# A change to a kernel

A Trainium2 kernel in raw Bass. Each change is traced through the code before it is run; then its result is given, and at the end why.

## The inputs

From the reference program:

~~~python
D_MODEL = 2048
BATCH = 1
SEQ = 256
DEPTH = 1
HEAD_DIM = 128
ATTN_Q_HEADS = 8
ATTN_KV_HEADS = 2
ATTN_GROUP = ATTN_Q_HEADS // ATTN_KV_HEADS
WINDOW = 128
ATTN_BLOCK = 128
ROPE_THETA = 10000.0
RET_HEADS = 8
RET_QK_DIM = 128
RET_V_DIM = 256
RET_CHUNK = 128
PEER_HEADS = 8
PEER_N_KEYS = 128
PEER_N_EXPERTS = PEER_N_KEYS * PEER_N_KEYS
PEER_TOPK = 16
PEER_KEY_DIM = 256
PEER_HALF_DIM = PEER_KEY_DIM // 2
PEER_TOKEN_BLOCK = 128
NORM_EPS = 1e-6
ATTN_Q_W = ATTN_Q_HEADS * HEAD_DIM
ATTN_KV_W = ATTN_KV_HEADS * HEAD_DIM
RET_QK_W = RET_HEADS * RET_QK_DIM
RET_V_W = RET_HEADS * RET_V_DIM
IN_WIDTHS = (ATTN_Q_W, ATTN_KV_W, ATTN_KV_W, RET_QK_W, RET_QK_W, RET_V_W, RET_V_W, D_MODEL, D_MODEL)
IN_WIDTH = ATTN_Q_W + 2 * ATTN_KV_W + 2 * RET_QK_W + 2 * RET_V_W + 2 * D_MODEL
D_MIX = D_MODEL
ATT_HEADS = (D_MIX // 2) // HEAD_DIM
D_ATT = ATT_HEADS * HEAD_DIM
D_RNN = D_MIX - D_ATT
RNN_BLOCKS = 8
RNN_BLOCK = D_RNN // RNN_BLOCKS
CONV_WIDTH = 4
LRU_C = 8.0
def setup_inputs(seed=0):
    out = dict(first_inputs(seed))
    for name, value in second_inputs(seed + 1).items():
        if name != "x":
            out[name + "_2"] = value
    return out
def setup_inputs(seed=0):
    import zlib
    import numpy as np
    out = dict(_drawn_inputs(seed))
    spreads = {}
    factors = {'attn_sinks': 3.276,
     'mix_norm_2': 3.021,
     'b_forget_2': 3.424,
     'q_norm_2': 8.0,
     'k_norm_2': 4.865,
     'b_rec_gate_2': 21.521,
     'b_in_gate_2': 8.0,
     'ple_norm_2': 64.0,
     'ffn_norm_2': 6.499}
    for name, (base, spread) in spreads.items():
        noise = np.random.default_rng([zlib.crc32(name.encode()), seed]).standard_normal(out[name].shape)
        drawn = base * np.exp(spread * noise) if base else spread * noise
        out[name] = __import__('jax').numpy.asarray(drawn.astype(out[name].dtype))
    for name, factor in factors.items():
        out[name] = (out[name] * factor).astype(out[name].dtype)
    return out
~~~

## The kernel

This version passes the check below. Parts that the changes do not touch are left out, as marked.

~~~python
import concourse.bass as bass
from concourse import mybir
from contextlib import ExitStack
P = 128
D = 2048
T2 = 2
KC = D // P
CH = 512
SLOTS = 4
UNIT = 4096
HEADS = 8
HD = 128
# ... lines 13 to 24 left out
QA, KA, VA, QR, KR, VR, GR, P1W = 0, 1024, 1280, 1536, 2560, 3584, 5632, 7680
GATE_A, GATE_R = P1W, P1W + D
Q2, K2, V2, RN2, P2W = 0, 1024, 2048, 3072, 4096
W2_F, W2_RX, W2_RG = 3072, 3080, 4104
UA, UB, UC, UD, UE, UF, UG = 0, 30, 58, 66, 74, 94, 102
QCA, QCB, QCC, QCD, QCE, QCF, QCH = 0, 15, 23, 27, 31, 41, 45
CREDITS = 4
CONST_AT = {}
CONST_W = 0
# ... lines 34 to 42 left out
    after = {6: [("tr", QA, QA, 512)], 7: [("tr", QA + 512, QA + 512, 512)], 8: [("tr", KA, KA, 256)],
             9: [("S", 0)], 10: [("T", 0), ("V", 0), ("S", 1)], 11: [("T", 1), ("V", 1), ("S", 2)],
             12: [("T", 2), ("V", 2), ("S", 3)], 13: [("T", 3), ("V", 3)],
             15: [("tr", QR, QR, 512)], 16: [("tr", QR + 512, QR + 512, 512)],
             17: [("tr", KR, KR, 512)], 18: [("tr", KR + 512, KR + 512, 512)],
             3: [("rope", 0)], 5: [("rope", 1)], 14: [("rope", 2), ("rope", 3)],
# ... lines 49 to 67 left out
def two_blocks(nc, A, consts, out):
    f32, u32 = mybir.dt.float32, mybir.dt.uint32
    ALU, ACT, AX = mybir.AluOpType, mybir.ActivationFunctionType, mybir.AxisListType.X
    AFTER1, AFTER2 = steps_of_first_block(), steps_of_second_block()
    ds = bass.ds
    ctx = ExitStack()
    with ctx:
        def sb(name, shape, dt=f32):
            return ctx.enter_context(nc.sbuf_tensor(name, shape, dt))
        def sem(name):
            return ctx.enter_context(nc.semaphore(name))
        H = sb("H", [P, T2, D])
        XT = sb("XT", [P, T2, D])
        XS = sb("XS", [P, T2, D])
        W = sb("W", [P, SLOTS, UNIT])
        big = sb("big", [P, 19456])
        C = sb("C", [P, CONST_W])
        gains_raw = big[:, 0:256].rearrange("p (a n) -> p a n", a=2)
        GT = sb("GT", [P, 144])
        WR = sb("WR", [P, KC, 36])
# ... lines 88 to 93 stand in the diff
            return C[:, CONST_AT[name][0]:CONST_AT[name][1]]
        ident = const("ident")
        eps, iota = const("eps"), const("iota64")
# ... lines 97 to 103 left out
        P1 = big[:, 0:2 * P1W].rearrange("p (t n) -> p t n", t=2)
        KDEC = big[:, 15360:16384].rearrange("p (h d) -> p h d", h=8)
        IN = big[:, 18432:18944].rearrange("p (b t c) -> p b t c", b=2, t=2)
        KV = big[:, 18944:19456].rearrange("p (b e) -> p b e", b=2)
        QT = big[:, 0:4096].rearrange("p (t n) -> p t n", t=2)
        KT = big[:, 4096:6144].rearrange("p (b n) -> p b n", b=16)
        KEYS = big[:, 6144:8192].rearrange("p (b d) -> p b d", b=16)
        S = big[:, 8192:12288].rearrange("p (t b n) -> p t b n", t=2, b=16)
        HN = big[:, 12288:16384].rearrange("p (t n) -> p t n", t=2)
        GROW = big[:, 16384:18432]
# ... lines 114 to 120 left out
        DIAG = big[:, 18944:19456].rearrange("p (b s) -> p b s", b=4)
        PF = big[:, 18432:18944].rearrange("p (a h b) -> p a h b", a=4, h=8)
        P2 = big[:, 0:2 * P2W].rearrange("p (t n) -> p t n", t=2)
# ... lines 124 to 134 left out
        CT = small[:, 384:640]
# ... lines 136 to 139 left out
        XTE = XS[:, :, :].rearrange("p b (k s) -> p b k s", k=KC)
        PACK_W = PACKED + CAP
        XPA = XT[:, :, :].rearrange("p t n -> p (t n)")[:, 0:7 * PACK_W].rearrange("p (k s) -> p k s", k=7)
        XPB = big[:, 0:9 * PACK_W].rearrange("p (k s) -> p k s", k=9)
        PIN = big[:, 5184:5696].rearrange("p (t n) -> p t n", t=2)
        PINT = big[:, 5696:6208].rearrange("p (t n) -> p t n", t=2)
# ... lines 146 to 152 left out
        SELP = big[:, 8256:9280].rearrange("p (t s) -> p t s", t=2)
        iota512 = big[:, 9280:9792]
        PICK = big[:, 10304:10368].rearrange("p (t e) -> p t e", t=2)
# ... lines 156 to 168 left out
        PLACE = big[:, 10944:10948].rearrange("p (q t) -> p q t", q=2)
        WD = big[:, 11264:19456].rearrange("p (e f n) -> p e f n", e=2, f=2)
        WUP = big[:, 11264:15360].rearrange("p (k n) -> p k n", k=2)
        ss, rms, rstd = small[:, 0:2], small[:, 2:4], small[:, 4:6]
        mx, nmx, rs, es, rden = (small[:, 8 + 4 * j:12 + 4 * j] for j in range(5))
        STATS = small[:, 32:128].rearrange("p (g s) -> p g s", g=16)
        MV = small[:, 128:160].rearrange("p (g s) -> p g s", g=16)
# ... lines 176 to 187 left out
        RL = small[:, 32:112].rearrange("p (t e) -> p t e", t=2)
# ... lines 189 to 195 left out
        bank = [ctx.enter_context(nc.psum_tensor(f"bank{i}", [P, CH], f32)) for i in range(8)]
        w_loaded = [sem(f"w_loaded{s}") for s in range(SLOTS)]
        w_used = sem("w_used")
        set_free = sem("set_free")
        x_loaded, c_loaded, g_loaded = sem("x_loaded"), sem("c_loaded"), sem("g_loaded")
# ... lines 201 to 206 stand in the diff
        scored, scores_ready, exp_ready, probs_ready = (
            sem(n) for n in ("scored", "scores_ready", "exp_ready", "probs_ready"))
        probs_turned, probs_kept, attended, attn_kept = (
            sem(n) for n in ("probs_turned", "probs_kept", "attended", "attn_kept"))
# ... lines 211 to 214 left out
        keys_loaded, grow_loaded, hn_ready = sem("keys_loaded"), sem("grow_loaded"), sem("hn_ready")
        keys_turned, keys_kept, peer_scored, s_kept = (
            sem(n) for n in ("keys_turned", "keys_kept", "peer_scored", "s_kept"))
# ... lines 218 to 231 left out
        routed, route_in, route_exp, comb_ready = (
            sem(n) for n in ("routed", "route_in", "route_exp", "comb_ready"))
        ranked, rounds_ready, sel_ready, iota_loaded = (
            sem(n) for n in ("ranked", "rounds_ready", "sel_ready", "iota_loaded"))
        places_ready, packed_mm, packed_act, packed_dve, begin_ready, windows, window_ready = (
            sem(n) for n in ("places_ready", "packed_mm", "packed_act", "packed_dve", "begin_ready", "windows",
                             "window_ready"))
# ... lines 239 to 243 left out
        scat_mm, scat_added, moe_done = (sem(n) for n in ("scat_mm", "scat_added", "moe_done"))
# ... lines 245 to 247 left out
        def unit_count(u):
            return 16 * (u // SLOTS + 1)
# ... lines 250 to 255 left out
        def packed(k):
            return XPA[:, k, 0:PACKED] if k < 7 else XPB[:, k - 7, 0:PACKED]
# ... lines 258 to 270 left out
        def _(sp):
            def load(u, src, i=None, per=0, n=CH):
                if u >= SLOTS:
                    sp.wait_ge(w_used, i * per + (u - SLOTS + 1) if i is not None else u - SLOTS + 1)
                sp.dma_start(slot(u, n), src).then_inc(w_loaded[u % SLOTS], 16)
# ... lines 276 to 285 stand in the diff
                    load(UA + 4 + j, rows(w_in, 8 * (j % 2), 8, i * (2 * CH) + (2 + j // 2) * CH), i, 4)
            for u in (28, 29):
                load(u, rows(w_in, 8 * (u % 2), 8, CH * 14))
# ... lines 289 to 367 left out
            for n in range(4):
                sp.wait_ge(out_ready, n + 1)
                sp.dma_start(out_t[:, :, CH * n:CH * (n + 1)], H[:, :, CH * n:CH * (n + 1)]).then_inc(out_stored, 16)
            sp.wait_ge(out_stored, 64)
        @block.gpsimd
# ... lines 373 to 379 stand in the diff
            for name in ("conv_b_2", "b_rec_gate_2", "b_in_gate_2", "lru_lambda_2"):
                pool.dma_start(gains_raw[r:r + 8, 1, :], A[name].rearrange("o (k p) -> (o k) p", p=P)).then_inc(g_loaded, 16)
                r += 8
            pool.dma_start(rowc[:, 0:8], A["attn_sinks"].to_broadcast([P, 8])).then_inc(rows_loaded, 16)
# ... lines 384 to 393 stand in the diff
            pool.wait_ge(hn_ready, 2)
# ... lines 395 to 410 left out
            with pool.Fori(0, n_rounds) as r:
                pool.wait_ge(begin_ready, r + 1)
                pool.sem_inc(windows, 1)
                with pool.Fori(0, PAIRS // 2) as i:
                    for p in range(2):
                        pool.wait_ge(gu_used, r * (2 * PAIRS) + i * 4 + (2 * p + 2))
                        pool.sem_inc(windows, 1)
                        for e in range(2):
# ... lines 419 to 421 left out
                            last = pool.tensor_copy(XTE[:, p, 7:16, cols], XPB[:, :, ds(at, CAP)])
                        last.then_inc(window_ready, 1)
        @block.tensor
        def _(pe):
            turns = 0
# ... lines 427 to 470 stand in the diff
                for c in range(0, n, 256):
                    if turns >= 4:
                        pe.wait_ge(turn_kept, turns - 3)
                    for t in range(T2):
                        for b in range(2):
                            at = src + c + b * P
                            last = pe.transpose(bank[4 + turns % 4][:, (2 * t + b) * P:(2 * t + b + 1) * P],
# ... lines 478 to 525 left out
            def retention(i):
# ... lines 527 to 539 left out
                if i:
# ... lines 541 to 548 left out
                    pe.matmul(o[:, 0:256], IN[:, h % 2, 0, :], P1[:, 0, v:v + 256], start=True, stop=True)
# ... lines 550 to 561 stand in the diff
            for u in range(UB + 28):
# ... lines 563 to 570 stand in the diff
                        q = QCB + 2 * n + j // 2
                        if j % 2 == 0:
                            wait_set(q)
                        unit_natural(u, bank[2 * (q % 2):2 * (q % 2) + 2], xt, 8 * (j % 2), 8, j % 2 == 0, j % 2 == 1)
# ... lines 575 to 584 left out
                for step in AFTER1.get(u, ()):
# ... lines 586 to 593 left out
                        values(step[1])
# ... lines 595 to 607 stand in the diff
            last.then_inc(keys_turned, 1)
            pe.wait_ge(keys_kept, 4)
            pe.wait_ge(set_free, CREDITS + 2 * (QCD + 4))
# ... lines 611 to 630 left out
            for c, (kind, n) in enumerate(CHUNK_E):
                q = QCE + c
                ps = bank[2 * (q % 2):2 * (q % 2) + 2]
                for half in range(2):
                    u = UE + 2 * c + half
                    if half == 0:
                        wait_set(q)
# ... lines 638 to 644 stand in the diff
                            turn(P2, step[1], step[3])
# ... lines 646 to 678 left out
                                      start=False, stop=True).then_inc(cum_done, 1)
# ... lines 680 to 691 stand in the diff
                mm = pe.matmul(bank[5][:, o:o + EXPERTS], tri[:, a:a + P], PICK[:, 0, :], start=True, stop=o == 0)
            pe.matmul(bank[5][:, EXPERTS:2 * EXPERTS], tri[:, 0:P], PICK[:, 1, :], start=False, stop=True)
            for t in range(T2):
                mm = pe.matmul(bank[5][:, 2 * EXPERTS:3 * EXPERTS], tri[:, P:2 * P], PICK[:, t, :],
                               start=t == 0, stop=t == 1)
# ... lines 697 to 702 stand in the diff
                for t in range(T2):
                    mm = pe.matmul(bank[4 + k % 4][:, :], XS[:, t, k * P:(k + 1) * P], SELP[:, t, :],
                                   start=t == 0, stop=t == 1)
                mm.then_inc(packed_mm, 1)
            pe.wait_ge(packed_act, 8)
# ... lines 708 to 716 left out
            with pe.Fori(0, n_rounds) as r:
                with pe.Fori(0, PAIRS // 2) as i:
                    for p in range(2):
# ... lines 720 to 744 left out
                        for n in range(4):
                            for f in range(2):
                                for e in range(2):
                                    lo, hi = e * CAP, (e + 1) * CAP
                                    mm = pe.matmul(bank[4 + n][lo:hi, :], HIDT[:, p, f, lo:hi], WD[:, e, f, n * CH:(n + 1) * CH],
                                                   start=f == 0, stop=f == 1)
# ... lines 751 to 757 stand in the diff
            for n in range(4):
                q = QCH + n
                if n >= 2:
                    pe.wait_ge(out_ready, n - 1)
                for t in range(T2):
                    for k in range(2):
                        mm = pe.matmul(bank[4 + 2 * (n % 2) + t][:, :], PINT[:, t, k * P:(k + 1) * P],
                                       WUP[:, k, n * CH:(n + 1) * CH], start=k == 0, stop=k == 1)
                mm.then_inc(up_done, 1)
                wait_set(q)
                for j in range(2):
                    u = UG + 2 * n + j
# ... lines 770 to 775 stand in the diff
        @block.scalar
        def _(act):
            def root_mean_square(ready, value, done):
                act.wait_ge(ready, value)
                for t in range(T2):
# ... lines 781 to 791 stand in the diff
                for c in range(0, n, 256):
                    act.wait_ge(turned, turns + 1)
                    act.activation(buf[:, :, dst + c:dst + c + 256],
                                   bank[4 + turns % 4][:, :].rearrange("p (t s) -> p t s", t=2), ACT.Copy).then_inc(turn_kept, 1)
# ... lines 796 to 807 left out
            def keep_probs(n):
# ... lines 809 to 811 left out
                for kt in range(nk // P):
                    last = act.activation(pt[:, kt, :], bank[6 + kt][:, :], ACT.Copy)
                    if kt == nk // P - 1:
                        last.then_inc(probs_kept, 1)
            def keep_attended(n):
                buf, cq, _, _, _, _ = att(n)
# ... lines 818 to 834 stand in the diff
                    elif step[0] == "S":
# ... lines 836 to 853 left out
                    elif step[0] == "gate":
                        _, n, which = step
                        act.wait_ge(w_used, u + 1)
                        if n:
                            act.wait_ge(merged, n)
# ... lines 859 to 867 stand in the diff
                    for half in range(2):
                        act.activation(QT[:, :, ds(i * (2 * CH) + (c * CH + half * 256), 256)].rearrange("p t (b n) -> p b t n", b=2),
                                       bank[2 * ((QCD + c) % 2) + half][:, :].rearrange("p (b t s) -> p b t s", b=2, t=2),
                                       ACT.Copy).then_inc(set_free, 1)
            act.wait_ge(keys_turned, 1)
# ... lines 873 to 882 stand in the diff
                act.activation(gates, gates, ACT.Exp).then_inc(gate_exp, 1)
# ... lines 884 to 902 left out
            for c, (kind, n) in enumerate(CHUNK_E):
                q = QCE + c
                for half in range(2):
# ... lines 906 to 918 left out
                    for step in AFTER2.get(2 * c + half, ()):
# ... lines 920 to 936 left out
                        elif step[0] == "lru":
# ... lines 938 to 946 left out
                            act.activation(TMP, TMP, ACT.Sqrt).then_inc(gap_root, 1)
                        elif step[0] == "FC":
                            act.wait_ge(cum_done, 1)
                            act.activation(CT[0:8, :], bank[5][0:8, 0:256], ACT.Copy).then_inc(cum_kept, 1)
                        elif step[0] == "qknorm":
# ... lines 952 to 965 stand in the diff
                with act.Fori(0, PAIRS // 2) as i:
                    for p in range(2):
                        act.wait_ge(gu_used, r * (2 * PAIRS) + i * 4 + (2 * p + 6))
                        act.activation(SIL, bank[2][:, 0:DE], ACT.Silu).then_inc(silu_ready, 1)
                        act.wait_ge(selt_mm, r * PAIRS + i * 2 + (p + 1))
                        act.activation(HS[:, p, :], bank[3][:, :], ACT.Copy).then_inc(selt_kept, 1)
# ... lines 972 to 1003 stand in the diff
                n = 2 * heads * 64
# ... lines 1005 to 1014 left out
            def prepare(n):
# ... lines 1016 to 1037 left out
                if n < 4:
                    TT(rden, rs, es, ALU.add)
                    dve.drain()
                    dve.reciprocal(rden, rden)
                else:
                    dve.reciprocal(rden, rs)
# ... lines 1044 to 1057 stand in the diff
                    if step[0] == "rope":
                        which = step[1]
                        at, heads, chunks = ((QA, 8, 2), (KA, 2, 3), (QR, 8, 5), (KR, 8, 7))[which]
                        dve.wait_ge(set_free, CREDITS + 2 * chunks)
                        last = rope(at, heads)
# ... lines 1063 to 1102 left out
                    elif step[0] == "merge":
# ... lines 1104 to 1108 left out
                        for t in range(T2):
                            TT(XSf[:, t * CH:(t + 1) * CH], XSf[:, t * CH:(t + 1) * CH], bank[4 + t][:, :], ALU.mult)
                            TT(XSf[:, (2 + t) * CH:(3 + t) * CH], XSf[:, (2 + t) * CH:(3 + t) * CH], bank[6 + t][:, :], ALU.mult)
                        dve.drain()
# ... lines 1113 to 1130 stand in the diff
                blocks = [(h, q) for h in range(h0, h0 + 2) for q in range(2)]
                dve.wait_ge(s_kept, g + 1)
# ... lines 1133 to 1222 left out
            dve.reciprocal(rstd, rms)
            dve.wait_ge(grow_loaded, 32)
            dve.drain()
# ... lines 1226 to 1232 stand in the diff
            for u in range(20):
                for step in AFTER2.get(u, ()):
# ... lines 1235 to 1296 left out
                    elif step[0] == "qknorm":
# ... lines 1298 to 1313 left out
                        xg = x.rearrange("p t (h d) -> p (t) h d", d=HD)
# ... lines 1315 to 1331 stand in the diff
                for t in range(T2):
                    dve.max(TOPV[:, t, g, :], seen[:, t, :])
                dve.drain()
                for t in range(T2):
# ... lines 1336 to 1412 left out
            dve.tensor_reduce(most, over, AX, ALU.add)
            dve.drain()
            TS(rounds, most, 1.0, None, ALU.add)
            dve.drain()
# ... lines 1417 to 1423 stand in the diff
                    for t in range(T2):
                        TS(SELW[:, buf, t, e * CAP:(e + 1) * CAP], iota, rank[:, t, e0 + e:e0 + e + 1],
# ... lines 1426 to 1457 left out
                dve.sem_inc(begin_ready, 1)
# ... lines 1459 to 1465 stand in the diff
                x = XSf[:, 2 * (n % 2) * CH:2 * (n % 2 + 1) * CH].rearrange("p (t n) -> p t n", t=2)
                for t in range(T2):
# ... lines 1468 to 1517 left out
    consts = nc.dram_tensor("consts", (P, CONST_W + PACKED), mybir.dt.float32, kind="ExternalInput").ap()
# ... lines 1519 to 1522 left out
~~~

## The check

Each version is built for the chip and then run in the instruction-level simulator with its race detector on. The run must end, and the outputs must be finite and agree with the reference within bounds. A version can fail by a data race, a semaphore race, a deadlock, NaN or inf, wrong values, a read of memory that it has not written, or a refusal by the build. The simulator fills memory that was never written with NaN and refuses most reads of bytes that still belong to an earlier tile. The race detector takes semaphore waits and drains, with what follows from them, as order. Queue order serves between TensorE's matmuls and transposes, except in the row-tile case below; on another engine it does not order a compute instruction's write after an earlier compute instruction's read, whatever the distance. It also counts as data races, when nothing orders them, two engines on one PSUM bank and 32-partition quadrant, reads included; two matmuls from different row tiles of one tiling mode into one bank and quadrant; and two Pool instructions in which different Q7 cores both read or both write the same 16 partitions, the cores being counted from each operand's start partition. A wait on an engine's compute instruction covers its earlier compute instructions. Most reads of SBUF or PSUM bytes last written under another tensor's name are refused, padding included.

## Change 1, to the kernel above

~~~diff
--- before.py
+++ after.py
@@ -88,6 +88,8 @@
         WF = sb("WF", [P, KC, 8])
         rowc = sb("rowc", [P, 272])
         small = sb("small", [P, 640])
+        parts = sb("parts", [P, T2, 4])
+        GP = sb("GP", [P, KC])
         idx_all = big[:, 4608:4864].bitcast(u32).rearrange("p (t n) -> p t n", t=2)
         gate_all = big[:, 4864:5120].rearrange("p (t n) -> p t n", t=2)
         def const(name):
@@ -201,6 +203,8 @@
         rows_loaded = sem("rows_loaded")
         gt_turned, gt_ready = sem("gt_turned"), sem("gt_ready")
         rms_ready, xs_ready, x_turned = sem("rms_ready"), sem("xs_ready"), sem("x_turned")
+        ident_loaded, norm_gains_loaded, rstd_ready, parts_ready, sum_ready = (
+            sem(n) for n in ("ident_loaded", "norm_gains_loaded", "rstd_ready", "parts_ready", "sum_ready"))
         xt_act, xt_dve = sem("xt_act"), sem("xt_dve")
         roped = sem("roped")
         turned, turn_kept = sem("turned"), sem("turn_kept")
@@ -276,10 +280,12 @@
             def rows(w, k0, k, c, n=CH):
                 return w.rearrange("(k p) n -> p k n", p=P)[:, k0:k0 + k, ds(c, n)]
             w_in, w_ab, w_rb, w_out = A["w_in"][0], A["w_attn_branch"][0], A["w_ret_branch"][0], A["w_out"][0]
+            sp.dma_start(C[:, 0:P], consts[:, 0:P]).then_inc(ident_loaded, 16)
             sp.dma_start(H[:, :, :], A["x"][0].rearrange("(t p) n -> p t n", p=P)).then_inc(x_loaded, 16)
-            sp.dma_start(C[:, :], consts[:, 0:CONST_W]).then_inc(c_loaded, 16)
-            sp.wait_ge(g_loaded, 10 * 16)
-            for u in range(4):
+            sp.wait_ge(norm_gains_loaded, 5 * 16)
+            load(0, rows(w_in, 0, 8, 0))
+            sp.dma_start(C[:, P:], consts[:, P:CONST_W]).then_inc(c_loaded, 16)
+            for u in range(1, 4):
                 load(u, rows(w_in, 8 * (u % 2), 8, CH * (u // 2)))
             with sp.Fori(0, 6) as i:
                 for j in range(4):
@@ -373,7 +379,7 @@
         def _(pool):
             r = 0
             for name in ("attn_norm", "ffn_norm", "mix_norm_2", "ffn_norm_2", "ple_norm_2"):
-                pool.dma_start(gains_raw[r:r + 16, 0, :], A[name].rearrange("o (k p) -> (o k) p", p=P)).then_inc(g_loaded, 16)
+                pool.dma_start(gains_raw[r:r + 16, 0, :], A[name].rearrange("o (k p) -> (o k) p", p=P)).then_inc(norm_gains_loaded, 16)
                 r += 16
             pool.dma_start(gains_raw[0:32, 1, :], A["conv_w_2"].rearrange("o c (k p) -> (o c k) p", p=P)).then_inc(g_loaded, 16)
             r = 32
@@ -384,10 +390,9 @@
             pool.dma_start(rowc[:, 8:16], A["b_forget_2"].to_broadcast([P, 8])).then_inc(rows_loaded, 16)
             pool.dma_start(rowc[:, 16:144], A["q_norm_2"].to_broadcast([P, P])).then_inc(rows_loaded, 16)
             pool.dma_start(rowc[:, 144:272], A["k_norm_2"].to_broadcast([P, P])).then_inc(rows_loaded, 16)
-            pool.dma_start(WR[:, :, 0:4], A["w_router_group_2"][0].rearrange("(p k) n -> p k n", p=P)).then_inc(rows_loaded, 16)
-            pool.dma_start(WR[:, :, 4:36], A["w_router_expert_2"][0].rearrange("(p k) n -> p k n", p=P)).then_inc(rows_loaded, 16)
-            pool.wait_ge(gt_ready, 2)
-            pool.dma_start(GT[:, 48:64], A["ffn_norm_2"].rearrange("o (p k) -> p (o k)", p=P)).then_inc(rows_loaded, 16)
+            pool.dma_start(WR[:, :, 0:4], A["w_router_group_2"][0].rearrange("(k p) n -> p k n", p=P)).then_inc(rows_loaded, 16)
+            pool.dma_start(WR[:, :, 4:36], A["w_router_expert_2"][0].rearrange("(k p) n -> p k n", p=P)).then_inc(rows_loaded, 16)
+            pool.dma_start(GP[:, :], A["ffn_norm_2"].rearrange("o (p k) -> p (o k)", p=P)).then_inc(rows_loaded, 16)
             pool.dma_start(WF[:, :, :], A["w_in_2"][0].rearrange("(k p) n -> p k n", p=P)[:, :, W2_F:W2_F + 8]).then_inc(rows_loaded, 16)
             down_t, up_t = A["peer_expert_down"][0], A["peer_expert_up"][0]
             pool.wait_ge(w_used, UE)
@@ -427,44 +432,67 @@
             def xt(k, t):
                 return XT[:, t, k * P:(k + 1) * P]
             def turn_norm(j):
-                pe.wait_ge(xs_ready, 2 * (j + 1))
+                pe.wait_ge(xs_ready, 2)
                 for k in range(KC):
                     if k >= 4:
                         pe.wait_ge(xt_dve if k % 2 else xt_act, 8 * j + (k - 4) // 2 + 1)
                     for t in range(T2):
                         last = pe.transpose(bank[4 + k % 4][:, t * P:(t + 1) * P], XS[:, t, k * P:(k + 1) * P], ident)
                     last.then_inc(x_turned, 1)
-                pe.wait_ge(xt_act, 8 * (j + 1))
-                pe.wait_ge(xt_dve, 8 * (j + 1))
-            def wait_unit(u, i=None, per=0):
-                pe.wait_ge(w_loaded[u % SLOTS], i * (16 * per // SLOTS) + unit_count(u) if i is not None else unit_count(u))
-            def wait_set(q, i=None):
-                pe.wait_ge(set_free, i * 4 + (2 * q + 2) if i is not None else 2 * q + 2)
-            def unit_natural(u, ps, lhs, k0, kn, first, last_unit, i=None, per=0):
-                wait_unit(u, i, per)
+            def turn_raw(j, ks, banks=4):
+                for k in ks:
+                    if k >= banks:
+                        pe.wait_ge(xt_dve if k % 2 else xt_act, 8 * j + (k - banks) // 2 + 1)
+                    for t in range(T2):
+                        last = pe.transpose(bank[4 + k % banks][:, t * P:(t + 1) * P], H[:, t, k * P:(k + 1) * P], ident)
+                    last.then_inc(x_turned, 1)
+            def wait_xt(j, k):
+                pe.wait_ge(xt_dve if k % 2 else xt_act, 8 * j + k // 2 + 1)
+            def wait_unit(u):
+                pe.wait_ge(w_loaded[u % SLOTS], unit_count(u))
+            def wait_set(q):
+                pe.wait_ge(set_free, 2 * q + 2)
+            def unit_natural(u, ps, lhs, k0, kn, first, last_unit, fresh=None):
+                wait_unit(u)
                 w = slot(u, CH)
                 for t in range(T2):
                     for k in range(kn):
+                        if fresh is not None and t == 0:
+                            wait_xt(fresh, k0 + k)
                         mm = pe.matmul(ps[t][:, :], lhs(k0 + k, t), w[:, k, :],
                                        start=first and k == 0, stop=last_unit and k == kn - 1)
                 mm.then_inc(w_used, 1)
-            def chunk_turned(u, ps, i=None, per=0):
-                wait_unit(u, i, per)
-                wait_unit(u + 1, i, per)
+            def chunk_turned(u, ps, fresh=None):
+                wait_unit(u)
+                wait_unit(u + 1)
                 for b in range(4):
                     o = ps[b // 2][:, (b % 2) * 256:(b % 2 + 1) * 256].rearrange("p (t s) -> p t s", t=2)
                     for k in range(KC):
+                        if fresh is not None and b == 0:
+                            wait_xt(fresh, k)
                         mm = pe.matmul(o, slot(u + k // 8, CH)[:, k % 8, b * P:(b + 1) * P],
                                        XT[:, :, k * P:(k + 1) * P], start=k == 0, stop=k == KC - 1)
                 mm.then_inc(w_used, 2)
-            def square(u0, q0, lhs):
-                with pe.Fori(0, 2) as i:
-                    for c in range(2):
-                        q, u = q0 + c, u0 + 2 * c
-                        wait_set(q, i)
-                        ps = bank[2 * (q % 2):2 * (q % 2) + 2]
-                        for j in range(2):
-                            unit_natural(u + j, ps, lhs, 8 * j, 8, j == 0, j == 1, i, 4)
+            def square(u0, q0, lhs, j, banks):
+                for c in range(4):
+                    q, u = q0 + c, u0 + 2 * c
+                    wait_set(q)
+                    ps = bank[2 * (q % 2):2 * (q % 2) + 2]
+                    unit_natural(u, ps, lhs, 0, 8, True, False)
+                    if c:
+                        pe.wait_ge(set_free, CREDITS + 2 * q)
+                        turn_raw(j, range(4 * c - 4, 4 * c), banks)
+                    unit_natural(u + 1, ps, lhs, 8, 8, False, True)
+                    if c and j == 3:
+                        route(range(4 * c - 4, 4 * c))
+                pe.wait_ge(set_free, CREDITS + 2 * (q0 + 4))
+                turn_raw(j, range(12, KC), banks)
+            def route(ks):
+                for k in ks:
+                    wait_xt(3, k)
+                    for t in range(T2):
+                        mm = pe.matmul(bank[6 + t][:, 0:36], xt(k, t), WR[:, k, :], start=k == 0, stop=k == KC - 1)
+                return mm
             def turn(buf, src, n):
                 nonlocal turns
                 pe.wait_ge(attn_kept, scored_so_far) if scored_so_far else None
@@ -550,12 +578,13 @@
                     pe.matmul(o[:, 256:512], IN[:, h % 2, 1, :], P1[:, 1, v:v + 256], start=True, stop=False)
                     pe.matmul(o[:, 256:512], P1[:, 1, QR + h * P:QR + (h + 1) * P], KV[:, h % 2, :],
                               start=False, stop=True).then_inc(ret_out, 1)
-            pe.wait_ge(c_loaded, 16)
-            pe.wait_ge(g_loaded, 10 * 16)
-            pe.transpose(bank[4][:, 0:80], gains_raw[0:80, 0, :], ident[0:80, 0:80])
-            pe.transpose(bank[5][:, 0:64], gains_raw[0:64, 1, :], ident[0:64, 0:64]).then_inc(gt_turned, 1)
-            pe.wait_ge(gt_ready, 2)
-            turn_norm(0)
+            pe.wait_ge(ident_loaded, 16)
+            pe.wait_ge(norm_gains_loaded, 5 * 16)
+            pe.transpose(bank[2][:, 0:80], gains_raw[0:80, 0, :], ident[0:80, 0:80]).then_inc(gt_turned, 1)
+            pe.wait_ge(x_loaded, 16)
+            turn_raw(0, range(KC))
+            pe.wait_ge(g_loaded, 5 * 16)
+            pe.transpose(bank[3][:, 0:64], gains_raw[0:64, 1, :], ident[0:64, 0:64]).then_inc(gt_turned, 1)
             ready = {QA: (roped, 1), QA + 512: (roped, 1), KA: (roped, 2), QR: (roped, 3), QR + 512: (roped, 3),
                      KR: (roped, 4), KR + 512: (roped, 4), **{GR + 512 * j: (ret_ready, 1) for j in range(4)},
                      **{VR + 512 * j: (merged, j + 1) for j in range(4)}}
@@ -563,8 +592,11 @@
                 if u < UB:
                     if u % 2 == 0:
                         wait_set(u // 2)
+                    if u == 2:
+                        pe.wait_ge(gt_ready, 2)
                     q = u // 2
-                    unit_natural(u, bank[2 * (q % 2):2 * (q % 2) + 2], xt, 8 * (u % 2), 8, u % 2 == 0, u % 2 == 1)
+                    unit_natural(u, bank[2 * (q % 2):2 * (q % 2) + 2], xt, 8 * (u % 2), 8, u % 2 == 0, u % 2 == 1,
+                                 0 if u < 2 else None)
                 else:
                     n, j = (u - UB) // 7, (u - UB) % 7
                     if j < 4:
@@ -595,13 +627,11 @@
                     elif step[0] == "R":
                         retention(step[1])
             pe.wait_ge(turn_kept, turns)
-            square(UC, QCC, lambda k, t: P1[:, t, GR + k * P:GR + (k + 1) * P])
-            turn_norm(1)
-            with pe.Fori(0, 2) as i:
-                for c in range(2):
-                    q, u = QCD + c, UD + 2 * c
-                    wait_set(q, i)
-                    chunk_turned(u, bank[2 * (q % 2):2 * (q % 2) + 2], i, 4)
+            square(UC, QCC, lambda k, t: P1[:, t, GR + k * P:GR + (k + 1) * P], 1, 4)
+            for c in range(4):
+                q, u = QCD + c, UD + 2 * c
+                wait_set(q)
+                chunk_turned(u, bank[2 * (q % 2):2 * (q % 2) + 2], 1 if c == 0 else None)
             pe.wait_ge(keys_loaded, 16)
             for b in range(16):
                 last = pe.transpose(bank[4 + b // 4][:, (b % 4) * P:(b % 4 + 1) * P], KEYS[:, b, :], ident)
@@ -638,7 +668,7 @@
                     if kind in ("q", "k", "v"):
                         unit_natural(u, ps, xt, 8 * half, 8, half == 0, half == 1)
                     elif half == 1:
-                        chunk_turned(u - 1, ps)
+                        chunk_turned(u - 1, ps, 2 if c == 0 else None)
                     for step in AFTER2.get(2 * c + half, ()):
                         if step[0] == "tr":
                             pe.wait_ge(qk_ready, ready2[step[1]])
@@ -680,12 +710,8 @@
             pe.wait_ge(attn_kept, 8)
             pe.wait_ge(rnn_ready, 1)
             square(UF, QCF, lambda k, t: P2[:, t, k * P:(k + 1) * P] if k < 8 else
-                   P2[:, t, RN2 + (k - 8) * P:RN2 + (k - 7) * P])
-            turn_norm(3)
-            for t in range(T2):
-                for k in range(KC):
-                    mm = pe.matmul(bank[4][:, 64 * t:64 * t + 36], xt(k, t), WR[:, k, :], start=k == 0, stop=k == KC - 1)
-            mm.then_inc(routed, 1)
+                   P2[:, t, RN2 + (k - 8) * P:RN2 + (k - 7) * P], 3, 2)
+            route(range(12, KC)).then_inc(routed, 1)
             pe.wait_ge(comb_ready, 1)
             tri = const("tri")
             for o, a in ((0, 0), (EXPERTS, P)):
@@ -697,6 +723,7 @@
             mm.then_inc(ranked, 1)
             pe.wait_ge(set_free, CREDITS + 2 * QCH)
             pe.wait_ge(places_ready, 1)
+            pe.wait_ge(xs_ready, 4)
             for k in range(KC):
                 if k >= 4:
                     pe.wait_ge(packed_dve if k % 2 else packed_act, (k - 4) // 2 + 1)
@@ -751,7 +778,8 @@
                             mm.then_inc(dn_used if n == 3 else y_mm, 1)
             for n in range(4):
                 scatter(n, 1, n_rounds * (2 * PAIRS) + (n // 2 + 1), n_rounds * (8 * PAIRS) + (2 * n + 7))
-            turn_norm(4)
+            pe.wait_ge(moe_done, 1)
+            turn_raw(4, range(KC))
             pe.wait_ge(ple_loaded, 32)
             turn(PIN, 0, 256)
             pe.wait_ge(turn_kept, turns)
@@ -770,6 +798,8 @@
                     wait_unit(u)
                     for t in range(T2):
                         for k in range(8):
+                            if n == 0 and t == 0:
+                                wait_xt(4, 8 * j + k)
                             mm = pe.matmul(bank[2 * (q % 2) + t][:, :], xt(8 * j + k, t), slot(u, CH)[:, k, :],
                                            start=j == 0 and k == 0, stop=j == 1 and k == 7)
                     mm.then_inc(w_used, 1)
@@ -781,11 +811,22 @@
                     act.activation(XS[:, t, :], H[:, t, :], ACT.Square, accum_out=ss[:, t:t + 1])
                 act.drain()
                 act.activation(rms, ss, ACT.Sqrt, scale=1.0 / D, bias=eps).then_inc(done, 1)
-            def keep_norm(j):
-                for k in range(0, KC, 2):
+            def keep_norm(j, k0=0, k1=KC, banks=4):
+                for k in range(k0, k1, 2):
                     act.wait_ge(x_turned, KC * j + k + 1)
-                    act.activation(XT[:, :, k * P:(k + 1) * P], bank[4 + k % 4][:, 0:256].rearrange("p (t s) -> p t s", t=2),
+                    act.activation(XT[:, :, k * P:(k + 1) * P], bank[4 + k % banks][:, 0:256].rearrange("p (t s) -> p t s", t=2),
                                    ACT.Copy, scale=GT[:, 16 * j + k:16 * j + k + 1]).then_inc(xt_act, 1)
+            def keep_square(q0, j, banks):
+                for c in range(4):
+                    keep_norm(j, 4 * c, 4 * c + 4, banks)
+                    act.wait_ge(set_free, CREDITS + 2 * (q0 + c + 1))
+                    for t in range(T2):
+                        last = act.activation(XS[:, t, c * CH:(c + 1) * CH], H[:, t, c * CH:(c + 1) * CH], ACT.Square,
+                                              accum_out=parts[:, t, c:c + 1])
+                last.then_inc(parts_ready, 1)
+                act.wait_ge(sum_ready, parts_of[j])
+                act.activation(rms, ss, ACT.Sqrt, scale=1.0 / D, bias=eps).then_inc(rms_ready, 1)
+            parts_of = {1: 1, 3: 2}
             turns = 0
             def keep_turned(buf, dst, n):
                 nonlocal turns
@@ -818,17 +859,18 @@
                 h0, t, _ = group(n)
                 act.wait_ge(attended, n + 1)
                 act.activation(buf[:, t, cq + h0 * P:cq + h0 * P + CH], bank[4][:, :], ACT.Copy).then_inc(attn_kept, 1)
+            act.wait_ge(gt_ready, 1)
+            keep_norm(0)
             act.wait_ge(c_loaded, 16)
             root_mean_square(x_loaded, 16, rms_ready)
-            act.wait_ge(gt_ready, 2)
-            keep_norm(0)
+            act.wait_ge(rstd_ready, 1)
             for u in range(UB + 28):
                 if u < UB and u % 2:
                     c = u // 2
                     act.wait_ge(w_used, u + 1)
                     for t in range(T2):
                         act.activation(P1[:, t, c * CH:(c + 1) * CH], bank[2 * (c % 2) + t][:, :],
-                                       ACT.Silu if c * CH >= GR else ACT.Copy).then_inc(set_free, 1)
+                                       ACT.Silu if c * CH >= GR else ACT.Copy, scale=rstd[:, t:t + 1]).then_inc(set_free, 1)
                 for step in AFTER1.get(u, ()):
                     if step[0] == "tr":
                         keep_turned(P1, step[2], step[3])
@@ -859,9 +901,8 @@
                         q = QCB + 2 * n + which
                         for t in range(T2):
                             act.activation(XSf[:, (2 * which + t) * CH:(2 * which + t + 1) * CH],
-                                           bank[2 * (q % 2) + t][:, :], ACT.Sigmoid).then_inc(set_free, 1)
-            root_mean_square(set_free, CREDITS + 2 * QCD, rms_ready)
-            keep_norm(1)
+                                           bank[2 * (q % 2) + t][:, :], ACT.Sigmoid, scale=rstd[:, t:t + 1]).then_inc(set_free, 1)
+            keep_square(QCC, 1, 4)
             with act.Fori(0, 2) as i:
                 for c in range(2):
                     act.wait_ge(w_used, i * 4 + (UD + 2 * c + 2))
@@ -873,10 +914,11 @@
             for b in range(4):
                 act.activation(KT[:, 4 * b:4 * b + 4, :], bank[4 + b][:, :].rearrange("p (b n) -> p b n", b=4),
                                ACT.Copy).then_inc(keys_kept, 1)
+            act.wait_ge(rstd_ready, 2)
             for r in range(8):
                 act.wait_ge(peer_scored, r + 1)
                 act.activation(S[:, r // 4, 4 * (r % 4):4 * (r % 4) + 4, :], bank[4 + r % 4][:, :].rearrange("p (b n) -> p b n", b=4),
-                               ACT.Copy).then_inc(s_kept, 1)
+                               ACT.Copy, scale=rstd[:, r // 4:r // 4 + 1]).then_inc(s_kept, 1)
             def gate_exps(g):
                 act.wait_ge(best_ready, g + 1)
                 gates = gate_all[:, g // 4, (g % 4) * BATCH:(g % 4 + 1) * BATCH]
@@ -952,14 +994,17 @@
                             act.wait_ge(hsq_ready, step[1] + 1)
                             act.activation(hrms, hrms, ACT.Sqrt, scale=1.0 / HD, bias=eps).then_inc(hrms_ready, 1)
             act.wait_ge(rows_loaded, 8 * 16)
-            root_mean_square(set_free, CREDITS + 2 * QCH, rms_ready)
-            keep_norm(3)
+            keep_square(QCF, 3, 2)
+            act.wait_ge(rstd_ready, 3)
+            for t in range(T2):
+                act.activation(XS[:, t, :].rearrange("p (k d) -> p k d", k=KC), H[:, t, :].rearrange("p (d k) -> p k d", k=KC),
+                               ACT.Copy, scale=rstd[:, t:t + 1]).then_inc(xs_ready, 1)
             act.wait_ge(route_in, 1)
             act.activation(GEXP, GEXP, ACT.Exp)
             act.activation(RSC[:, :, 0:1], RSC[:, :, 0:1], ACT.Exp).then_inc(route_exp, 1)
             for k in range(0, KC, 2):
                 act.wait_ge(packed_mm, k + 1)
-                act.activation(packed(k), bank[4 + k % 4][:, :], ACT.Copy, scale=GT[:, 48 + k:49 + k]).then_inc(packed_act, 1)
+                act.activation(packed(k), bank[4 + k % 4][:, :], ACT.Copy, scale=GP[:, k:k + 1]).then_inc(packed_act, 1)
             act.wait_ge(rounds_ready, 1)
             n_rounds = act.value_load(rounds[0:1, 0:1], min_val=1, max_val=MAX_ROUNDS)
             with act.Fori(0, n_rounds) as r:
@@ -972,32 +1017,28 @@
                         for n in (0, 2):
                             act.wait_ge(y_mm, r * (3 * PAIRS) + i * 6 + (3 * p + n + 1))
                             act.activation(YS[:, n * CH:(n + 1) * CH], bank[4 + n][:, :], ACT.Copy).then_inc(y_act, 1)
-            root_mean_square(moe_done, 1, rms_ready)
             keep_norm(4)
             keep_turned(PINT, 0, 256)
+            root_mean_square(moe_done, 1, rms_ready)
+            act.wait_ge(rstd_ready, 4)
             for n in range(4):
                 act.wait_ge(w_used, UG + 2 * n + 2)
                 if n >= 2:
                     act.wait_ge(out_ready, n - 1)
                 for t in range(T2):
                     act.activation(XSf[:, (2 * (n % 2) + t) * CH:(2 * (n % 2) + t + 1) * CH],
-                                   bank[2 * ((QCH + n) % 2) + t][:, :], ACT.Sigmoid).then_inc(set_free, 1)
+                                   bank[2 * ((QCH + n) % 2) + t][:, :], ACT.Sigmoid, scale=rstd[:, t:t + 1]).then_inc(set_free, 1)
         @block.vector
         def _(dve):
             TT, TS, STT = dve.tensor_tensor, dve.tensor_scalar, dve.scalar_tensor_tensor
-            def scale_norm(j):
+            def scale_turned(j, k0=0, k1=KC, banks=4):
+                for k in range(k0 + 1, k1, 2):
+                    dve.wait_ge(x_turned, KC * j + k + 1)
+                    TS(XT[:, :, k * P:(k + 1) * P], bank[4 + k % banks][:, 0:256].rearrange("p (t s) -> p t s", t=2),
+                       GT[:, 16 * j + k:16 * j + k + 1], None, ALU.mult).then_inc(xt_dve, 1)
+            def keep_rstd(j):
                 dve.wait_ge(rms_ready, j + 1)
-                dve.reciprocal(rstd, rms)
-                dve.drain()
-                for t in range(T2):
-                    x, o = H[:, t, :], XS[:, t, :]
-                    if j == 3:
-                        x, o = x.rearrange("p (d k) -> p k d", k=KC), o.rearrange("p (k d) -> p k d", k=KC)
-                    TS(o, x, rstd[:, t:t + 1], None, ALU.mult).then_inc(xs_ready, 1)
-                for k in range(1, KC, 2):
-                    dve.wait_ge(x_turned, KC * j + k + 1)
-                    TS(XT[:, :, k * P:(k + 1) * P], bank[4 + k % 4][:, 0:256].rearrange("p (t s) -> p t s", t=2),
-                       GT[:, 16 * j + k:16 * j + k + 1], None, ALU.mult).then_inc(xt_dve, 1)
+                dve.reciprocal(rstd, rms).then_inc(rstd_ready, 1)
             def rope(at, heads):
                 x = P1[:, :, at:at + heads * HD].rearrange("p t (h d) -> p t h d", d=HD)
                 x1, x2 = x[:, :, :, 0:64], x[:, :, :, 64:128]
@@ -1044,14 +1085,14 @@
                 dve.drain()
                 TT(sm[:, :, 0:nk], sm[:, :, 0:nk], rden.unsqueeze(2).to_broadcast([P, 4, nk]), ALU.mult).then_inc(probs_ready, 1)
             dve.sem_inc(set_free, CREDITS)
+            dve.wait_ge(gt_turned, 1)
+            dve.tensor_copy(GT[:, 0:80], bank[2][:, 0:80]).then_inc(gt_ready, 1)
+            dve.drain()
+            scale_turned(0)
+            dve.wait_ge(gt_turned, 2)
+            dve.tensor_copy(GT[:, 80:144], bank[3][:, 0:64]).then_inc(gt_ready, 1)
+            keep_rstd(0)
             dve.wait_ge(c_loaded, 16)
-            dve.wait_ge(g_loaded, 10 * 16)
-            dve.wait_ge(gt_turned, 1)
-            dve.tensor_copy(GT[:, 0:48], bank[4][:, 0:48])
-            dve.tensor_copy(GT[:, 64:80], bank[4][:, 64:80]).then_inc(gt_ready, 1)
-            dve.tensor_copy(GT[:, 80:144], bank[5][:, 0:64]).then_inc(gt_ready, 1)
-            dve.wait_ge(gt_ready, 2)
-            scale_norm(0)
             dve.wait_ge(rows_loaded, 8 * 16)
             for u in range(UB + 28):
                 for step in AFTER1.get(u, ()):
@@ -1113,18 +1154,25 @@
                         m = P1[:, :, VR + n * CH:VR + (n + 1) * CH]
                         TT(m, XSf[:, 0:1024].rearrange("p (t n) -> p t n", t=2),
                            XSf[:, 1024:2048].rearrange("p (t n) -> p t n", t=2), ALU.add).then_inc(merged, 1)
-            def add_square(u0, q0):
-                with dve.Fori(0, 2) as i:
-                    for c in range(2):
-                        dve.wait_ge(w_used, i * 4 + (u0 + 2 * c + 2))
-                        for t in range(T2):
-                            h = H[:, t, ds(i * (2 * CH) + c * CH, CH)]
-                            TT(h, bank[2 * ((q0 + c) % 2) + t][:, :], h, ALU.add).then_inc(set_free, 1)
-            add_square(UC, QCC)
-            scale_norm(1)
+            def add_square(u0, q0, j, banks):
+                for c in range(4):
+                    dve.wait_ge(w_used, u0 + 2 * c + 2)
+                    for t in range(T2):
+                        h = H[:, t, c * CH:(c + 1) * CH]
+                        TT(h, bank[2 * ((q0 + c) % 2) + t][:, :], h, ALU.add).then_inc(set_free, 1)
+                    scale_turned(j, 4 * c, 4 * c + 4, banks)
+            def add_parts():
+                parts_seen[0] += 1
+                dve.wait_ge(parts_ready, parts_seen[0])
+                dve.tensor_reduce(ss, parts[:, :, :], AX, ALU.add).then_inc(sum_ready, 1)
+            parts_seen = [0]
+            add_square(UC, QCC, 1, 4)
+            add_parts()
+            keep_rstd(1)
             dve.wait_ge(grow_loaded, 16)
+            dve.drain()
             for t in range(T2):
-                TT(HN[:, t, :], XS[:, t, :], GROW, ALU.mult).then_inc(hn_ready, 1)
+                STT(HN[:, t, :], H[:, t, :], rstd[:, t:t + 1], GROW, ALU.mult, ALU.mult).then_inc(hn_ready, 1)
             def choose(g):
                 t, h0 = g // 4, 2 * (g % 4)
                 hs = slice(h0, h0 + 2)
@@ -1226,7 +1274,12 @@
             for t in range(T2):
                 STT(H[:, t, :], H[:, t, :], rstd[:, t:t + 1], GROW, ALU.mult, ALU.mult).then_inc(x2_ready, 1)
             dve.wait_ge(x2_ready, 2)
-            scale_norm(2)
+            dve.wait_ge(rms_ready, 3)
+            dve.reciprocal(rstd, rms)
+            dve.drain()
+            for t in range(T2):
+                TS(XS[:, t, :], H[:, t, :], rstd[:, t:t + 1], None, ALU.mult).then_inc(xs_ready, 1)
+            scale_turned(2)
             dve.memset(RX[:, :, 0:4], 0.0)
             dve.memset(CT, 0.0)
             dve.drain()
@@ -1315,17 +1368,20 @@
                         TT(xg, xg, qk_gain[which].unsqueeze(1).unsqueeze(1).to_broadcast([P, 2, 8, HD]), ALU.mult).then_inc(qk_ready, 1)
                     elif step[0] == "S":
                         prepare(step[1])
-            add_square(UF, QCF)
             dve.sem_inc(hid_ready, 1)
             dve.sem_inc(scat_added, 8)
             dve.sem_inc(y_act, 2)
             dve.sem_inc(y_dve, 2)
             dve.memset(RL[:, :, 4:8], LOWEST)
-            scale_norm(3)
+            add_square(UF, QCF, 3, 2)
+            add_parts()
+            dve.wait_ge(rms_ready, 4)
+            dve.reciprocal(rstd, rms).then_inc(rstd_ready, 1)
+            dve.drain()
             dve.wait_ge(routed, 1)
-            logits = bank[4][:, 0:128].rearrange("p (t e) -> p t e", t=2)
-            dve.tensor_copy(RL[:, :, 0:4], logits[:, :, 0:4])
-            dve.tensor_copy(RL[:, :, 8:40], logits[:, :, 4:36])
+            for t in range(T2):
+                TS(RL[:, t, 0:4], bank[6 + t][:, 0:4], rstd[:, t:t + 1], None, ALU.mult)
+                TS(RL[:, t, 8:40], bank[6 + t][:, 4:36], rstd[:, t:t + 1], None, ALU.mult)
             dve.drain()
             for g in range(2):
                 seen = RL[:, :, 0:8] if g == 0 else ML
@@ -1417,7 +1473,7 @@
             dve.sem_inc(rounds_ready, 1)
             for k in range(1, KC, 2):
                 dve.wait_ge(packed_mm, k + 1)
-                TS(packed(k), bank[4 + k % 4][:, :], GT[:, 48 + k:49 + k], None, ALU.mult).then_inc(packed_dve, 1)
+                TS(packed(k), bank[4 + k % 4][:, :], GP[:, k:k + 1], None, ALU.mult).then_inc(packed_dve, 1)
             n_rounds = dve.value_load(rounds[0:1, 0:1], min_val=1, max_val=MAX_ROUNDS)
             def select(buf, rank, weight, e0):
                 for e in range(2):
@@ -1459,7 +1515,8 @@
             add_rows(n_rounds * (8 * PAIRS))
             dve.drain()
             dve.sem_inc(moe_done, 1)
-            scale_norm(4)
+            scale_turned(4)
+            keep_rstd(4)
             for n in range(4):
                 dve.wait_ge(set_free, CREDITS + 2 * (QCH + n + 1))
                 dve.wait_ge(up_done, n + 1)
~~~

### Trace

1. Hunks in order.
- Buffers: `parts` [P,2,4] and `GP` [P,16], 96 bytes per partition.
- Semaphores: `ident_loaded`, `norm_gains_loaded`, `rstd_ready`, `parts_ready`, `sum_ready`.
- SP: ident columns, x, unit 0, the remaining consts, units 1 to 3.
- Pool: five norm gains on their own semaphore; WR in `(k p)` order; `GP` takes the `(p k)` copy of `ffn_norm_2`.
- PE helpers: `turn_norm` loses its two closing waits; new `turn_raw`, `wait_xt`, `route`; `square` unrolled with turns inside.
- PE body: gain transposes move to banks 2 and 3; `fresh` waits; routing in banks 6 and 7; `turn_raw(4)`.
- ACT: `keep_norm` ranges, `keep_square`, rstd as the scale of drains, XS written for packing.
- DVE: `scale_turned`, `keep_rstd`, `add_parts`; logits scaled by rstd.

2. Space and loads. The left-out `CONST_W` prevents a total; growth is 96 bytes. `norm_gains_loaded` gets 5 increments of 16 and `g_loaded` the other 5. `rows_loaded` gets sinks, forget, q, k, two WR, GP and WF: 8, equal to `8 * 16`. The position of ident in C is left out; `C[:, 0:P]` and `C[:, P:]` are disjoint.

3. Start. PE transposes gains to bank 2, then turns H after `pe.wait_ge(x_loaded, 16)`. DVE copies `GT[:, 0:80]`, increments `gt_ready` to 1, drains, then scales odd k; ACT waits `gt_ready` 1. For k=4 PE waits `xt_act` 1 (k=0 drained); for k=15, `xt_dve` 6 (k=11 drained). Does unit 2 overwrite bank 2 or 3 before the copies? `if u == 2: pe.wait_ge(gt_ready, 2)` prevents it. Units 0 and 1 take `wait_xt(0, k)` for k 0 to 15 in their t=0 pass, so every bank 4 to 7 is drained before a later `turn`.

4. Could P1 overwrite `gains_raw` early? ACT writes P1 after `w_used` 2, and PE's second gain transpose precedes unit 0. Ordered.

5. rstd. `rstd_ready` becomes 1, 2, 3, 4 for j = 0, 1, 3, 4, matching the ACT waits. `rms_ready` waits are 1 to 5. DVE's rewrite of rstd for j=1 follows `rms_ready` 2, which ACT raises after its Sigmoid drains. The S drain scales by `rstd[:, r // 4]`, tokens on partitions; the scores are linear in the query, so the factor may move there.

6. `square` with j=1. At c=1 PE waits `CREDITS + 2 * q`, so chunk 0 of H is added; k 0 to 3 are turned. DVE, after adding chunk 0, waits for x_turned 18 and 20; ACT waits 17 and 19. At c=3 k 8 to 11 are turned, and k 12 to 15 follow the last add. No cycle: PE's turns need only an add that precedes DVE's wait. `chunk_turned(u, ..., 1 if c == 0 else None)` waits for all 16 k before the key transposes reuse banks 4 to 7.

7. `square` with j=3, banks=2. k=2 waits `xt_act` 25, meaning k=0 left bank 4; k=3 waits `xt_dve` 25, meaning k=1 left bank 5. `route` waits each k and accumulates in banks 6 and 7, one group per bank, so no start flag clears the other group. `route(range(12, KC))` waits for k=12 to 15, so bank 5 is free for the `tri` matmuls.

8. parts and XS. ACT's last Square raises `parts_ready`; DVE reduces to ss and raises `sum_ready`; ACT takes the root. ACT's second XS write comes after that round trip, which orders it after the Squares. PE packs after `xs_ready` 4. `XS` holds H at d*16+k in block k, and `GP[d, k]` is that element's gain, so the values agree. The early RL memset shares `small` with names in left-out lines, which cannot be judged.

9. j=2. `turn_norm(2)` no longer ends with waits, and XT is protected by `fresh=2` at c=0 only where that chunk's kind is turned. `CHUNK_E` is left out, so this stays open.

10. j=4: which line now stands for the removed waits? PE runs `pe.wait_ge(moe_done, 1)`, `turn_raw(4, range(KC))`, `pe.wait_ge(ple_loaded, 32)`, `turn(PIN, 0, 256)`. The last trips: k=12 into bank 4 waits `xt_act` 32+5 (k=8); k=13 into bank 5 waits `xt_dve` 37 (k=9); k=14 into bank 6 waits `xt_act` 38 (k=10); k=15 into bank 7 waits `xt_dve` 38 (k=11). Nothing waits for the drains of k=12 to 15: counts 39 and 40 of either semaphore.

11. `turn` writes `bank[4 + turns % 4]`. Does its own code wait for these drains? `attn_kept` was met long before, as `pe.wait_ge(attn_kept, 8)` stands ahead of the UF square. `turn_kept, turns - 3` counts drains of earlier `turn` calls, and PE had waited for those of the first block; those counts come from `keep_turned`, not from `keep_norm` or `scale_turned`. `ple_loaded` is a DMA count. The first block's `tr` entries give 4+1+4+4 = 13 turns. Whatever the left-out second block adds, the bank is one of 4 to 7, and each holds an undrained k.

12. The reader is ACT `activation(XT[...], bank[4 + k % banks]...)` for k=12 or 14, or DVE `TS(XT[...], bank[...])` for k=13 or 15. Those wait for x_turned 64+k+1 and then read. PE's PIN transpose is later on PE than the k turns, but nothing orders it after the read. It writes columns 0 to 511 across 128 partitions, over the columns 0 to 255 being read. The old `xt_act`/`xt_dve` waits on `8 * (j + 1)` closed this. The new `wait_xt(4, 8 * j + k)` stands in the n loop, after `turn(PIN...)`, so it is too late.

13. Does the Trainium skill's page on PSUM soften this? It says TensorE writing a bank and quadrant while ScalarE or VectorE reads it is a collision that the hardware does not arbitrate, so an ordering must come from a semaphore; none exists. The later `pe.wait_ge(turn_kept, turns)` follows the write.

14. Remaining: at j=4 ACT's Square into XS follows `moe_done`, and DVE's final H writes follow x_turned 80 and `rms_ready` 5. Both closed.

15. Weighing: counts, values and deadlock checks close on the printed lines. The unordered PIN transpose over banks 4 to 7 exists on every schedule by the detector's rule. The forecast is a data race between PE and the drain engine at the PIN turn.

Verdict before the run: it fails with a data race (chance of passing: 6 in 100).

### Result

The version failed with a data race.

~~~text
PsumBankConflict: PSUM bank conflict (core 0): PE WRITE(bank5) and the earlier DVE READ(bank5) both use PSUM bank 5, partitions 0-31, and nothing orders them: the earlier instruction is DVE instruction #1552 and engine PE is only synchronized with DVE instructions through #1551.
Prior Instruction I-12991 : DVE TensorScalarPtr wait:S[x_turned]>=78 out=[dt.float32@XT_set+1664:[[4096, 128], [2048, 2], [1, 128]]] in=[dt.float32@bank5_set:[[512, 128], [1, 256]], dt.float32@GT_set+77:[[144, 128], [1, 1]]] op0=AluOpType.mult reverse0=False op1=AluOpType.bypass reverse1=False apply_transpose=False is_tensor_scalar_addr=False is_scalar_tensor_tensor=False is_tensor_tensor_scan=False negate_second_output=False  update:S[xt_dve]++1
Current Instruction I-8181 :  PE Matmult wait:S[turn_kept]>=34 out=[dt.float32@bank5_set:[[512, 128], [1, 128]]] in=[dt.float32@C_set:[[3281, 128], [1, 128]], dt.float32@big_set+5184:[[19456, 128], [1, 128]]] start_tensor_calc=True stop_tensor_calc=True is_transpose=True tile_size=(128, 128) tile_position=(0, 0) 
~~~

## Trying a fix

Steps 10 to 12 found it: `x_turned` >= 78 is 64 + 14, so the DVE reader drains k=13 from bank 5, while `turn(PIN, 0, 256)` (`turn_kept` >= 34, `big`+5184) writes that bank. Waits for k=12 to 15 must precede it; the `up_done` matmuls reuse banks 4 to 7 too.

~~~diff
--- before.py
+++ after.py
@@ -781,4 +781,6 @@
             pe.wait_ge(moe_done, 1)
             turn_raw(4, range(KC))
+            for k in range(12, KC):
+                wait_xt(4, k)
             pe.wait_ge(ple_loaded, 32)
             turn(PIN, 0, 256)
~~~

The four waits ask for 39 and 40 on both `xt_act` and `xt_dve`, the totals after five norms of eight drains each. Neither drain loop waits on the PIN turn, so no cycle arises. Every bank from 4 to 7 is then drained before PIN and the `up_done` matmuls write it. No buffer or semaphore is added. The remaining risk is a later fault in the final phase, whose PIN and WUP loads and last additions are partly left out; passing is likely. Chance of passing: 83 in 100.

The patched version passed the check.

The run passed, so the waits before `turn(PIN, 0, 256)` close the reported race; the patched version was not run on a chip. It cures the fault, with more order than "must precede it" needs: the PIN turn takes bank 5, so k=13 alone must. The wait for `turn_kept` after the PIN turn covers k=12 and 14 before the `up_done` matmuls, and the `wait_xt` of n=0 covers k=15 before bank 7's reuse. Of 39 and 40, 40 alone is a total.

## Why change 1 failed

The rule is on the Trainium skill's PSUM page: a TensorE write and a VectorE or ScalarE read of one bank and quadrant must be ordered. The page says the hardware neither arbitrates nor stalls, so a chip could raise the collision error and read wrong data. Before the change, the closing waits of `turn_norm` on `xt_act` and `xt_dve` at `8 * (j + 1)` gave that order.

The trace in hindsight. Steps 10 to 12 decided it; their counts 37, 37, 38 and 38 recompute.

Step 11, "The first block's `tr` entries give 4+1+4+4 = 13 turns", counts only the printed entries, so 13 is not shown to be the first block's total. The printed `ready` map also has GR and VR keys, and the message puts 37 turns before PIN. The step also rested on left-out `scored_so_far` code for `attn_kept`.

Step 15, "PIN transpose over banks 4 to 7", is false: 256 columns make one turn, into bank 5 only.

Steps 8 and 9 left the RL memset and `CHUNK_E` open because lines were left out. The patched version keeps both, so the check accepts them.

Step 6, "PE's turns need only an add that precedes DVE's wait", holds only for k 0 to 3: from k=4 `turn_raw` also waits for the drain of k-4, which was turned a chunk earlier, so there is still no cycle.

To carry over. When closing waits are taken out of a PSUM-turning helper and replaced by per-item waits in the consumer, check the next user of those banks at every call site: here another transpose stood before the consumer, and the counter it waited for did not cover the last four drains.
